# A change to a kernel

A Trainium2 kernel in Tile for eight cores. Each change is traced through the code before it is run; then its result is given, and at the end why.

## The inputs

From the reference program:

~~~python
D_MODEL = 1024
BATCH = 1
SEQ = 512
DEPTH = 2
CHUNK = 64
Q_BLOCK = 128
HEAD_DIM = 64
D_MIX = D_MODEL
A_HEADS = 6
A_LEFT_CHUNKS = 8
A_REL_MAX = 128
A_NUM_REL = CHUNK + A_REL_MAX
B_HEADS = 5
IDX_HEADS = 8
IDX_DIM = 32
TOPK_MAX = 256
C_HEADS = 5
C_Q_RANK = 384
C_KV_RANK = 256
C_NOPE = 64
C_ROPE = 32
C_V = 64
D_FF = 2816
ROPE_THETA = 10000.0
EPS = 1e-6
NEG = -1e30
A_W = A_HEADS * HEAD_DIM
B_W = B_HEADS * HEAD_DIM
C_W = C_HEADS * C_V
IN_SIZES = (A_W, A_W, A_W, B_W, B_W, B_W, IDX_HEADS * IDX_DIM, IDX_DIM, IDX_HEADS,
            C_Q_RANK, C_KV_RANK, C_ROPE)
D_IN = 3 * A_W + 3 * B_W + IDX_HEADS * IDX_DIM + IDX_DIM + IDX_HEADS + C_Q_RANK + C_KV_RANK + C_ROPE
kernel_name = "hybrid_streaming_chunkattn_dsa_mla_macaron"
_drawn_inputs = setup_float32
def setup_float32(seed: int = 0) -> dict:
    key = jax.random.key(0)
    ks = jax.random.split(key, 20)
    f32 = jnp.float32
    def nrm(k, shape, scale):
        return jax.random.normal(k, shape, f32) * scale
    def gain(k, n):
        return 1.0 + 0.02 * jax.random.normal(k, (DEPTH, n), f32)
    return {
        "x": jax.random.normal(ks[0], (BATCH, SEQ, D_MODEL), f32),
        "ffn1_norm": gain(ks[1], D_MODEL),
        "ffn1_w_gate": nrm(ks[2], (DEPTH, D_MODEL, D_FF), D_MODEL ** -0.5),
        "ffn1_w_up": nrm(ks[3], (DEPTH, D_MODEL, D_FF), D_MODEL ** -0.5),
        "ffn1_w_down": nrm(ks[4], (DEPTH, D_FF, D_MODEL), D_FF ** -0.5),
        "mix_norm": gain(ks[5], D_MODEL),
        "w_in": nrm(ks[6], (DEPTH, D_MODEL, D_IN), D_MODEL ** -0.5),
        "a_rel_bias": nrm(ks[7], (DEPTH, A_HEADS, A_NUM_REL), 0.1),
        "c_q_norm": gain(ks[8], C_Q_RANK),
        "c_kv_norm": gain(ks[9], C_KV_RANK),
        "c_w_uq": nrm(ks[10], (DEPTH, C_Q_RANK, C_HEADS * (C_NOPE + C_ROPE)), C_Q_RANK ** -0.5),
        "c_w_ukv": nrm(ks[11], (DEPTH, C_KV_RANK, C_HEADS * (C_NOPE + C_V)), C_KV_RANK ** -0.5),
        "w_out": nrm(ks[12], (DEPTH, D_MIX, D_MODEL), D_MIX ** -0.5),
        "ffn2_norm": gain(ks[13], D_MODEL),
        "ffn2_w_gate": nrm(ks[14], (DEPTH, D_MODEL, D_FF), D_MODEL ** -0.5),
        "ffn2_w_up": nrm(ks[15], (DEPTH, D_MODEL, D_FF), D_MODEL ** -0.5),
        "ffn2_w_down": nrm(ks[16], (DEPTH, D_FF, D_MODEL), D_FF ** -0.5),
        "final_norm": 1.0 + 0.02 * jax.random.normal(ks[17], (D_MODEL,), f32),
    }
def setup_float32(seed=0):
    import zlib
    import numpy as np
    out = dict(_drawn_inputs(seed))
    spreads = {}
    factors = {'ffn1_norm': 3.369,
     'mix_norm': 3.299,
     'a_rel_bias': 5.274,
     'c_q_norm': 8.0,
     'c_kv_norm': 8.0,
     'ffn2_norm': 4.291,
     'final_norm': 2.871}
    for name, (base, spread) in spreads.items():
        noise = np.random.default_rng([zlib.crc32(name.encode()), seed]).standard_normal(out[name].shape)
        drawn = base * np.exp(spread * noise) if base else spread * noise
        out[name] = __import__('jax').numpy.asarray(drawn.astype(out[name].dtype))
    for name, factor in factors.items():
        out[name] = (out[name] * factor).astype(out[name].dtype)
    return out
def setup_inputs():
    return {k: jnp.asarray(v).astype(jnp.bfloat16) for k, v in setup_float32(0).items()}
~~~

## The kernel

This version passes the check below. Parts that the changes do not touch are left out, as marked.

~~~python
import numpy as np
import ml_dtypes
import concourse.bass as bass
from concourse import mybir
F16 = mybir.dt.float16
F32 = mybir.dt.float32
BF = mybir.dt.bfloat16
ACT = mybir.ActivationFunctionType
ALU = mybir.AluOpType
AX = mybir.AxisListType
PSUM = bass.MemoryType.PSUM
G8 = [list(range(8))]
ALL = ("core_a", "core_b", "hbm")
EPS = 1e-6
NSTEP = 19
# ... lines 16 to 24 left out
def _tables():
# ... lines 26 to 61 left out
    t["ch"] = np.eye(128, dtype=np.float32).astype(np.float16)
# ... lines 63 to 71 left out
def kernel(tc, ins, outs):
    nc = tc.nc
    V, S, P, GP = nc.vector, nc.scalar, nc.tensor, nc.gpsimd
    tabs = {k: nc.inline_tensor(v, name="tab_" + k) for k, v in _tables().items()}
    from contextlib import ExitStack
    with ExitStack() as es:
        cpool = es.enter_context(tc.tile_pool(name="const", bufs=1))
        wpool = es.enter_context(tc.tile_pool(name="ffw", bufs=2))
        apool = es.enter_context(tc.tile_pool(name="atw", bufs=1))
        spool = es.enter_context(tc.tile_pool(name="sb", bufs=1))
        tpool = es.enter_context(tc.tile_pool(name="tmp", bufs=1))
        t2pool = es.enter_context(tc.tile_pool(name="tmp2", bufs=2))
        t3pool = es.enter_context(tc.tile_pool(name="tmp3", bufs=3))
        fpool = es.enter_context(tc.tile_pool(name="tmpf", bufs=5))
        ps = es.enter_context(tc.tile_pool(name="ps", bufs=6, space=PSUM))
        pm = es.enter_context(tc.tile_pool(name="pm", bufs=2, space=PSUM))
        def acc():
# ... lines 89 to 94 stand in the diff
        idb, jjb, twob, oneb = (cb[:, i * 128:(i + 1) * 128] for i in range(4))
        msel = cb[:, 512:768]
        X4 = spool.tile([128, 4, 1024], BF, name="b2")
        for h in range(2):
            nc.sync.dma_start(out=X4[:, :, h * 512:(h + 1) * 512], in_=ins["x"][0, :, h * 512:(h + 1) * 512].rearrange("(a p) c -> p a c", p=128))
        gst = cpool.tile([66, 128], BF, name="gst")
        goff = {}
        row = 0
        for nm in ("ffn1_norm", "mix_norm", "ffn2_norm", "c_q_norm", "c_kv_norm", "final_norm"):
            src = ins[nm]
            if nm == "final_norm":
                v = src[:].rearrange("(t p) -> t p", p=128)
            else:
                v = src[:, :].rearrange("l (t p) -> (l t) p", p=128)
            n = v.shape[0]
            S.dma_start(out=gst[row:row + n, :], in_=v)
            goff[nm] = (row, n // 2 if nm != "final_norm" else n)
            row += n
        cf = cpool.tile([128, 448], F32, name="cf")
        GP.dma_start(out=cf[:], in_=tabs["cf"][:, :])
        r64, r32, ii2, onef = cf[:, 0:128], cf[:, 128:256], cf[:, 256:320], cf[:, 320:448]
        idh = cpool.tile([128, 128], F16, name="idh")
# ... lines 117 to 123 left out
        def pump(n, after=None):
# ... lines 125 to 155 left out
        def plan_wo(l):
            wo = apool.tile([128, 8, 1024], BF, name="wo")
# ... lines 158 to 190 left out
        gps = pm.tile([128, 66], BF, name="sm")
# ... lines 192 to 194 left out
        def gain(nm, l):
            r0, n = goff[nm]
            return gains[:, r0 + l * n: r0 + (l + 1) * n]
# ... lines 198 to 201 left out
            tp = ps.tile([128, 512], BF, name="acc")
# ... lines 203 to 206 left out
        xT = spool.tile([128, 8, 64], F32, name="xT")
        def load_residual():
            xps = pm.tile([128, 8, 64], BF, name="sm")
# ... lines 210 to 213 left out
        mhalf = cpool.tile([64, 2], F32, name="mhalf")
        GP.memset(mhalf[:], -0.5)
        mone = cpool.tile([128, 1], F32, name="mone")
        GP.memset(mone[:], -1.0)
        rv = cpool.tile([64, 1], F32, name="rv")
        GP.memset(rv[:], 1.0)
        GR = cpool.tile([128, 8, 64], F32, name="GR")
        sq = cpool.tile([128, 8, 64], F32, name="sq")
        QD = cpool.tile([128, 2, 8, 128], F16, name="QD")
        GP.memset(QD[:], 0.0)
        QI = cpool.tile([128, 2, 8, 64], F16, name="QI")
        GP.memset(QI[:], 0.0)
        XB = cpool.tile([128, 6, 64], F32, name="XB")
        GP.memset(XB[:], 0.0)
# ... lines 228 to 230 left out
        def build_bias():
            bps = pm.tile([96, 2, 12], BF, name="sm")
            for i in range(2):
                P.transpose(bps[:, i, :], brow[:, i * 96:(i + 1) * 96], idb[0:12, 0:12])
            V.tensor_copy(bT[:], bps[:])
            ev = fpool.tile([12, 576], BF, name="f2k")
            for c0, c1 in ((0, 288), (288, 576)):
                p_ = sm()
                for i in range(2):
                    P.matmul(p_[0:12, 0:288], lhsT=bT[:, i, :], rhs=toep[:, i, c0:c1], start=(i == 0), stop=(i == 1))
                V.tensor_copy(ev[:, c0:c1], p_[0:12, 0:288])
            GP.dma_start(out=edr[:, :], in_=ev[:])
        def load_bias(l):
            bt = cpool.tile([128, 3, 512], BF, name="bias")
            base = edr[:, :]
            for t in range(3):
                for g in range(2):
                    hrow = l * 6 + 2 * t + g
                    src = bass.AP(base.tensor, hrow * 576, [[1, 64], [1, 512]])
# ... lines 250 to 256 stand in the diff
        def flat3(v4):
            return v4.rearrange("p r k t -> p r (k t)")
        def exchange(*jobs):
            with tc.collective(replica_groups=G8, shared_outs=[j[0] for j in jobs], sems=len(jobs)) as cc:
                for (o, i, kw), sem in zip(jobs, cc.sems):
                    inc = cc.remote_dma_broadcast_einops(o, i, remote_sem=sem, **kw)
                    cc.wait_inc(sem, inc, acquire=[o])
        def warm(n, after=None):
            p_ = sm()
            if after is not None:
                P.matmul(p_[0:1, 0:1], lhsT=after, rhs=after, start=True, stop=True)
            for _ in range(n):
                P.matmul(p_[:], lhsT=idb, rhs=cb[:, 0:512], start=True, stop=True)
        AG = dict(repeat="R p c -> S p R c")
        state = {}
        def start_norm(precise):
            state["hi"] = tpool.tile([128, 8, 64], F16, name="nhi8")
            state["lo"] = tpool.tile([128, 8, 64], F16, name="nlo8") if precise else None
        def norm_piece(pc):
            a, b_ = pc
            hi, lo = state["hi"], state["lo"]
            if lo is None:
                V.tensor_tensor(hi[:, a:b_, :], xT[:, a:b_, :], GR[:, a:b_, :], op=ALU.mult)
            else:
                xg = fpool.tile([128, b_ - a, 64], F32, name="f2k")
                V.tensor_tensor(xg[:], xT[:, a:b_, :], GR[:, a:b_, :], op=ALU.mult)
                S.copy(hi[:, a:b_, :], xg[:])
                V.tensor_tensor(lo[:, a:b_, :], xg[:], hi[:, a:b_, :], op=ALU.subtract)
            S.activation(sq[:, a:b_, :], xT[:, a:b_, :], ACT.Square)
        def rs_a():
            p_ = sm()
            for k in range(8):
                P.matmul(p_[0:64, 0:1], lhsT=sq[:, k, :], rhs=onef[:, 0:1], start=(k == 0), stop=(k == 7))
            vv = tpool.tile([64, 2], F32, name="nv")
            V.tensor_scalar(vv[:, 0:1], p_[0:64, 0:1], 1.0 / 1024, EPS, op0=ALU.mult, op1=ALU.add)
            V.tensor_scalar(vv[:, 1:2], vv[:, 0:1], rv[:], None, op0=ALU.mult)
            pw_ = tpool.tile([64, 2], F32, name="nrs")
            GP.tensor_tensor(pw_[:], vv[:], mhalf[:], op=ALU.pow)
            V.reciprocal(rv[:], vv[:, 0:1])
            return pw_
        def rs_b(pw_, nxt):
            dr = tpool.tile([64, 2, 64], F32, name="ndr")
            for i in range(2):
                V.tensor_scalar(dr[:, i, :], ii2[0:64, :], pw_[:, i:i + 1], None, op0=ALU.mult)
            p2_ = sm()
            P.matmul(p2_[:, 0:128], lhsT=onef[0:64, :], rhs=dr[:], start=True, stop=True)
            rc = tpool.tile([128, 2, 64], F32, name="rc")
            V.tensor_copy(rc[:], p2_[:, 0:128].rearrange("p (a b) -> p a b", b=64))
            GP.tensor_tensor(GR[:], gain(*nxt).unsqueeze(2).to_broadcast([128, 8, 64]),
                             rc[:, 0, :].unsqueeze(1).to_broadcast([128, 8, 64]), op=ALU.mult)
            return rc
        def ffn(l, which, precise, nxt, nxt_precise, npre=0, mid=None):
            wg, wu, wd = ffw[l, which]
            MS = (128, 128, 96)
# ... lines 311 to 321 left out
            def silu(f):
                M = MS[f]
                CB = CBs[0]
                gs = fpool.tile([128, 512], F32, name="f2k")
                V.tensor_tensor(gs[0:M, :], G[f][0:M, :], CB[0:M], op=ALU.mult)
                th = fpool.tile([128, 512], F32, name="f2k")
                S.activation(th[0:M, :], gs[0:M, :], ACT.Tanh, scale=0.5)
                us = fpool.tile([128, 512], F32, name="f2k")
                V.tensor_tensor(us[0:M, :], U[f][0:M, :], CB[0:M], op=ALU.mult)
                V.scalar_tensor_tensor(gs[0:M, :], th[0:M, :], 1.0, gs[0:M, :], op0=ALU.add, op1=ALU.mult)
                hi = spool.tile([128, 512], F16, name=f"ah{f}")
                if precise:
                    V.tensor_tensor(us[0:M, :], gs[0:M, :], us[0:M, :], op=ALU.mult)
                    S.copy(hi[0:M, :], us[0:M, :])
                    lo = spool.tile([128, 512], F16, name=f"al{f}")
                    V.tensor_tensor(lo[0:M, :], us[0:M, :], hi[0:M, :], op=ALU.subtract)
                    acts.append((hi, lo))
                else:
                    V.tensor_tensor(hi[0:M, :], gs[0:M, :], us[0:M, :], op=ALU.mult)
                    acts.append((hi,))
            def gates(f, ks, i):
                for w, o in ((wg, G[f]), (wu, U[f])):
                    for k in ks:
                        mm = P.matmul(o[0:MS[f], :], lhsT=w[:, k, f * 128:f * 128 + MS[f]], rhs=rhs[i][k],
                                      start=(i == 0 and k == 0), stop=(i == np_ - 1 and k == 7))
                return mm
            for f in range(3):
                G.append(acc())
                U.append(acc())
                if precise:
                    for k in range(8):
# ... lines 353 to 360 stand in the diff
                        load_residual()
                    pw_ = rs_a()
                if f == 1:
                    rc = rs_b(pw_, nxt)
                    CBt = spool.tile([128, 8, 64], F32, name="CB")
                    exchange((CBt[:], rc[:, 1, :], AG))
# ... lines 367 to 372 left out
            yp = [spool.tile([128, 4096], F16, name=f"b{2 + i}") for i in range(np_)]
            yr = [spool.tile([128, 4096], F16, name=f"b{i}") for i in range(np_)]
            ys = {}
            def down(dt, fs):
                if dt not in ys:
                    ys[dt] = acc()
                y = ys[dt]
                for f in fs:
                    for j, a in enumerate(acts[f]):
                        P.matmul(y[:], lhsT=wd[0:MS[f], f, dt * 128:(dt + 1) * 128], rhs=a[0:MS[f], :],
# ... lines 383 to 386 left out
                pc = PC[0] if dt < PC[0][1] else PC[1]
                dst = piece(yp[0], pc)[:, :, dt - pc[0], :]
                if dt % 2 == 0 or precise:
                    S.copy(dst, yv)
                else:
                    V.tensor_copy(dst, yv)
                if precise:
                    V.tensor_tensor(piece(yp[1], pc)[:, :, dt - pc[0], :], yv, dst, op=ALU.subtract)
# ... lines 395 to 404 left out
            for pc in PC:
                y = sm()
                n = 0
                w_ = (pc[1] - pc[0]) * 64
                for i in range(np_):
                    v_ = flat3(piece(yr[i], pc))
                    for r in range(8):
                        P.matmul(y[:, 0:w_], lhsT=idh[:], rhs=v_[:, r, :], start=(n == 0), stop=(n == 8 * np_ - 1))
                        n += 1
                xv = xT[:, pc[0]:pc[1], :].rearrange("p a b -> p (a b)")
                V.scalar_tensor_tensor(xv, y[:, 0:w_], 0.25, xv, op0=ALU.mult, op1=ALU.add)
                norm_piece(pc)
        def attn(l, precise, nxt):
            w, wrep, uqn, uqr, ukn, ukv = attw[l]
            hs = [state["hi"]] + ([state["lo"]] if precise else [])
            nh = len(hs)
            bias = biases[l]
            def proj(out, col):
                n = 0
                for p_ in hs:
                    for k in range(8):
                        P.matmul(out, lhsT=col(w[k]) if not isinstance(col, int) else wrep[:, k, col].rearrange("p a b -> p (a b)"), rhs=p_[:, k, :], start=(n == 0), stop=(n == 8 * nh - 1))
                        n += 1
            def cols(a, n=128):
                return lambda t: t[:, a:a + n]
            def b64(v, n):
                return v.unsqueeze(1).to_broadcast([v.shape[0], n, 64])
            def r64v(p_, n):
                return p_[:, 0:n * 64].rearrange("p (a b) -> p a b", b=64)
            def rot(x, nt, rm, ci):
                p_ = sm()
                P.matmul(p_[:, 0:nt * 64], lhsT=rm, rhs=x, start=True, stop=True)
                t1 = fpool.tile([128, 8, 64], F32, name="f2k")
                GP.tensor_tensor(t1[:, 0:nt, :], x, b64(ropet[:, ci, :], nt), op=ALU.mult)
# ... lines 439 to 450 stand in the diff
                for p_ in hs:
                    for k in range(8):
                        P.matmul(pw[64 * g:64 * g + 64, 0:8], lhsT=p_[:, k, :], rhs=w[k][:, 2400:2408],
                                 start=(n == 0), stop=(n == 8 * nh - 1))
                        n += 1
# ... lines 456 to 464 stand in the diff
            xi = fpool.tile([128, 4, 64], F32, name="f2k")
            V.tensor_tensor(xi[:], r64v(pI, 4), b64(cb_, 4), op=ALU.mult)
            t1, t2 = rot(xi[:], 4, r32, 2)
            cb8 = tpool.tile([128, 64], F32, name="cb8")
            GP.tensor_scalar(cb8[:], cb_, 0.125, None, op0=ALU.mult)
            iw = tpool.tile([128, 4], F32, name="iw")
            V.tensor_copy(iw[0:64, :], pw[0:64, 0:8:2])
            V.tensor_copy(iw[64:128, :], pw[64:128, 1:8:2])
            ri = fpool.tile([128, 4, 64], F32, name="f2k")
            V.tensor_tensor(ri[:], t1[:, 0:4, :], t2[:, 0:4, :], op=ALU.add)
            NI = 2 if precise else 1
            rh = spool.tile([128, 2, 4, 64], F16, name="al0")
            ksrc = spool.tile([128, 3, 64], F16, name="ksrc")
            S.copy(rh[:, 0], ri[:])
            S.copy(ksrc[:, 0:3:2, :], ri[:, 2:4, :])
            if precise:
                V.tensor_tensor(rh[:, 1], ri[:], rh[:, 0], op=ALU.subtract)
# ... lines 482 to 485 left out
            KX = spool.tile([128, 3072], F16, name="b2")
            KI = KX[:, 0:1536].rearrange("p (r a b) -> p r a b", r=8, a=3)
            KR = KI[:, :, 2, :]
            KL = KX[:, 1536:3072].rearrange("p (r b) -> p r b", r=8)
            exchange((KX[:, 0:1536].rearrange("p (r b) -> p r b", r=8), ksrc[:].rearrange("p a b -> p (a b)"), AG))
            for j in range(4):
# ... lines 492 to 501 stand in the diff
                sl = slice(64 * g, 64 * g + 64)
                V.tensor_tensor(QD[sl, 0, 0:3, 64 * g:64 * g + 64], pAv[sl, 0:3, :], b64(cb8[sl], 3), op=ALU.mult)
            vs = spool.tile([64, 1024], F16, name="tok")
            for c0, wc, n_ in ((0, 768, 384), (384, 1792, 320)):
                pv = sm()
                for k in range(8):
                    P.matmul(pv[0:64, 0:n_], lhsT=hs[0][:, k, :], rhs=w[k][:, wc:wc + n_], start=(k == 0), stop=(k == 7))
                S.activation(vs[:, c0:c0 + n_], pv[0:64, 0:n_], ACT.Copy, scale=cv)
            KT = spool.tile([128, 4096], F16, name="b1")
            KTa = KT[:, 0:1536].rearrange("p (r b) -> p r b", r=8)
            KTb = KT[:, 1536:4096].rearrange("p (r b) -> p r b", r=8)
            KTav = KTa.rearrange("p r (t k) -> p r t k", k=64)
            KTbv = KTb.rearrange("p r (t k) -> p r t k", k=64)
# ... lines 515 to 529 stand in the diff
            def dots(p4):
# ... lines 531 to 555 stand in the diff
            wsum(2, rl[2])
            wsum(3, rl[3])
            def bisect():
                sS = spool.tile([64, 512], F32, name="CB")
                rmx = tpool.tile([64, 1], F32, name="rmx")
                lo_ = tpool.tile([64, NSTEP + 1], F32, name="lo_")
                b_ = tpool.tile([64, NSTEP + 1], F32, name="b_")
                g_ = tpool.tile([64, NSTEP + 1], F32, name="g_")
                V.tensor_reduce(rmx[:], pS[0:64, :], axis=AX.X, op=ALU.max)
                V.tensor_reduce(lo_[:, 0:1], pS[0:64, :], axis=AX.X, op=ALU.min)
                V.tensor_tensor(sS[:], pS[0:64, :], maskt[0:64, :], op=ALU.add)
                rng = tpool.tile([64, 1], F32, name="rng")
                V.tensor_tensor(rng[:], rmx[:], lo_[:, 0:1], op=ALU.subtract)
                st = tpool.tile([64, NSTEP + 1], F32, name="steps")
                V.tensor_scalar(st[:], p2[:], rng[:], None, op0=ALU.mult)
                mB = spool.tile([64, 512], BF, name="al1")
                cnt = tpool.tile([64, NSTEP], F32, name="cnt")
# ... lines 573 to 575 left out
                for i in range(NSTEP):
                    base, off = (col(lo_, 0), col(st, 0)) if i == 0 else (col(b_, i), col(g_, i - 1))
                    V.scalar_tensor_tensor(mB[:], sS[:], base, off.to_broadcast([64, 512]), op0=ALU.subtract, op1=ALU.is_ge,
                                           accum_out=col(cnt, i))
                    if i > 0:
                        V.tensor_scalar(col(lo_, i), col(lo_, i - 1), col(g_, i - 1), None, op0=ALU.add)
                    V.tensor_scalar(col(g_, i), col(cnt, i), 127.5, col(st, i), op0=ALU.is_ge, op1=ALU.mult)
                    if i + 1 < NSTEP:
                        V.tensor_scalar(col(b_, i + 1), col(lo_, i), col(st, i + 1), None, op0=ALU.add)
                    yield g_[:, i:i + 1]
                V.tensor_tensor(col(lo_, NSTEP), col(lo_, NSTEP - 1), col(g_, NSTEP - 1), op=ALU.add)
                V.tensor_scalar(mB[:], sS[:], col(lo_, NSTEP), -1e30, op0=ALU.is_lt, op1=ALU.mult)
                got.append(mB)
            gen = bisect()
            got = []
            def bis(n):
                r = None
# ... lines 593 to 627 stand in the diff
            def scores_mm(t, last=True):
                s_ = acc()
                mm = []
                if t < 3:
                    mm.append((jjb, bias[:, t, :]))
                kt = KTav[:, :, t, :] if t < 3 else KTbv[:, :, t - 3, :]
                mm.append((QD[:, 0, t, :], kt))
                if precise and t >= 5:
                    mm.append((QD[:, 1, t, :], kt))
                    mm.append((QD[:, 0, t, :], KLv[:, :, t - 5, :]))
                if t >= 5:
                    mm.append((qr[0:KRR, 2 * t - 10:2 * t - 8, :], KR[0:KRR, :, :]))
                    mm.append((msel[0:1, 0:128] if t == 5 else msel[0:1, 128:256], maskt[0:1, :]))
                for n, (a, b_) in enumerate(mm):
                    mi = P.matmul(s_[:], lhsT=a, rhs=b_, start=(n == 0), stop=(t not in (3, 4, 5) and n == len(mm) - 1))
                banks[t] = s_
                return mi
            def smax(t):
                s_ = banks[t]
                nmx = t3pool.tile([128, 1], F32, name="nmx")
                V.tensor_reduce(nmx[:], s_[:], axis=AX.X, op=ALU.max, negate=True)
                pr = t3pool.tile([128, 512], F16, name="pr")
                den = t3pool.tile([128, 1], F32, name="den")
                S.activation(pr[:], s_[:], ACT.Exp, bias=nmx[:], accum_out=den[:])
                return pr, den
            def diag(pr, den, fast=False):
                rd = t3pool.tile([128, 1], F32, name="rd")
                if fast:
                    V.reciprocal(rd[:], den[:])
                else:
                    GP.tensor_tensor(rd[:], den[:], mone[:], op=ALU.pow)
                dg = t3pool.tile([128, 128], F16, name="dg")
                (V if fast else GP).tensor_scalar(dg[:], idh[:], rd[:], None, op0=ALU.mult)
                return pr, dg
            def transp(pr, dg):
                pt = acc()
                for b_ in range(4):
                    P.matmul(pt[:, b_ * 128:(b_ + 1) * 128], lhsT=pr[:, b_::4], rhs=dg[:], start=True, stop=True)
                pts = t2pool.tile([128, 4, 128], F16, name="pts")
                S.copy(pts[:], pt[:].rearrange("p (a b) -> p a b", b=128))
                return pts
            def values(t, pts):
                po = sm()
                for g in range(2):
                    for b_ in range(4):
                        P.matmul(po[64 * g:64 * g + 64, 0:64], lhsT=VT[:, b_, (2 * t + g) * 64:(2 * t + g + 1) * 64],
                                 rhs=pts[:, b_, 64 * g:64 * g + 64], start=(b_ == 0), stop=(b_ == 3))
                S.copy(oT[:, t, :], po[:, 0:64])
            def cproj(out, nk, col, parts):
                n = 0
                for p_ in parts:
                    for k in range(nk):
                        P.matmul(out, lhsT=col(k), rhs=p_[:, k, :], start=(n == 0), stop=(n == len(parts) * nk - 1))
# ... lines 681 to 687 stand in the diff
            cproj(pK[:, 128:192], 2, hd(ukn, 3, 2), ckv)
            pKv = r64v(pK, 3)
            S.copy(kts[64:128, 5, :], pKv[64:128, 0, :])
            S.copy(kts[:, 6:8, :], pKv[:, 1:3, :])
            if precise:
                klo = spool.tile([128, 3, 64], F16, name="klo")
# ... lines 694 to 707 stand in the diff
                         rhs=ukv[:, k, :].rearrange("p (h c) -> p h c", c=128)[:, :, 64:128], start=(k == 0), stop=(k == 1))
            vc = vs[:, 704:1024]
            S.copy(vc, pv[0:64, 0:320])
            jobs = [(KTb, kts[:, 3:8, :].rearrange("p a b -> p (a b)"), AG)]
            if precise:
                jobs.append((KL, klo[:].rearrange("p a b -> p (a b)"), AG))
                KLv = KL.rearrange("p r (t k) -> p r t k", k=64)
# ... lines 715 to 722 stand in the diff
            cproj(pQ[:, 64:128], 3, hd(uqn, 1, 2), cq)
            cproj(pQ[:, 128:192], 3, hd(uqn, 3, 2), cq)
            for g in range(2):
                sl = slice(64 * g, 64 * g + 64)
# ... lines 727 to 750 stand in the diff
            GP.tensor_tensor(qr[:, 1:6, :], t1[:, 0:5, :], t2[:, 0:5, :], op=ALU.add)
            if precise:
# ... lines 753 to 806 stand in the diff
            for t in (3, 4, 5):
                ss[t] = smax(t)
            for t in (3, 4, 5):
                ds[t] = diag(*ss[t], True)
# ... lines 811 to 834 stand in the diff
            P.transpose(yt[:, k, :], state["hi"][:, k, :], idh[:])
        pw_ = rs_a()
        yo = spool.tile([64, 1024], BF, name="tok")
        S.activation(yo[:], yt[:].rearrange("p a b -> p (a b)"), ACT.Copy, scale=pw_[:, 1:2])
        YO = spool.tile([128, 4, 1024], BF, name="b3")
        exchange((YO[:], yo[:], dict(repeat="R (a b) c -> S (R a) b c", sizes=dict(a=16, b=4))))
        nc.sync.dma_start(out=outs[0][0].rearrange("(p b) c -> p b c", b=4), in_=YO[:])
~~~

## The check

Each version is built for the chip and then run in the instruction-level simulator with its race detector on. The run must end, and the outputs must be finite and agree with the reference within bounds. A version can fail by a data race, a semaphore race, a deadlock, NaN or inf, wrong values, a read of memory that it has not written, or a refusal by the build. The simulator fills memory that was never written with NaN and refuses most reads of bytes that still belong to an earlier tile. Tile gives a tile its slot at its first write; tiles of one tag take their slots in the order in which the code first writes them, while other ready work may be reordered; a deadlock over slots is found when the kernel is built. The race detector takes semaphore waits and drains, with what follows from them, as order. Queue order serves between TensorE's matmuls and transposes, except in the row-tile case below; on another engine it does not order a compute instruction's write after an earlier compute instruction's read, whatever the distance. It also counts as data races, when nothing orders them, two engines on one PSUM bank and 32-partition quadrant, reads included; two matmuls from different row tiles of one tiling mode into one bank and quadrant; and two Pool instructions in which different Q7 cores both read or both write the same 16 partitions, the cores being counted from each operand's start partition. A wait on an engine's compute instruction covers its earlier compute instructions. Most reads of SBUF or PSUM bytes last written under another tensor's name are refused, padding included.

## Change 1, to the kernel above

~~~diff
--- before.py
+++ after.py
@@ -89,6 +89,7 @@
             return ps.tile([128, 512], F32, name="acc")
         def sm():
             return pm.tile([128, 512], F32, name="sm")
+        es.enter_context(tc.manual_schedule(engines={mybir.EngineType.PE, mybir.EngineType.Activation, mybir.EngineType.DVE}))
         pid = nc.sync.partition_id()
         cb = cpool.tile([128, 768], BF, name="cb")
         GP.dma_start(out=cb[:], in_=tabs["cb"][:, :])
@@ -250,7 +251,7 @@
                     S.dma_start(out=bt[g * 64:(g + 1) * 64, t, :], in_=src)
             GP.tensor_tensor(bt[:], bt[:], maskt[:].unsqueeze(1).to_broadcast([128, 3, 512]), op=ALU.add)
             biases[l] = bt
-        PC = ((0, 6), (6, 8))
+        PC = ((0, 5), (5, 8))
         def piece(flat, pc):
             a, b_ = pc
             return flat[:, a * 512:b_ * 512].rearrange("p (r k t) -> p r k t", r=8, t=64)
@@ -353,8 +354,8 @@
                         for i in range(2):
                             mm = gates(f, (k,), i)
                 else:
-                    mm = gates(f, range(0, 6), 0)
-                    mm = gates(f, (6, 7), 0)
+                    mm = gates(f, range(*PC[0]), 0)
+                    mm = gates(f, range(*PC[1]), 0)
                 if f == 0:
                     pump(npre, mm)
                     if precise:
@@ -439,12 +440,13 @@
                 t2 = fpool.tile([128, 8, 64], F32, name="f2k")
                 V.tensor_tensor(t2[:, 0:nt, :], r64v(p_, nt), b64(ropet[:, ci + 1, :], nt), op=ALU.mult)
                 return t1, t2
+            pw_ = rs_a()
             pI = acc()
             proj(pI[:, 0:64], cols(2112))
             proj(pI[:, 64:128], cols(2240))
-            pw_ = rs_a()
             proj(pI[:, 128:192], 0)
             proj(pI[:, 192:256], 1)
+            rc = rs_b(pw_, nxt)
             pw = acc()
             for g in range(2):
                 n = 0
@@ -456,9 +458,6 @@
             kts = spool.tile([128, 8, 64], F16, name="ah0")
             pA = acc()
             for i in (3, 4, 5):
-                proj(pA[:, i * 64:(i + 1) * 64], cols(i * 128))
-            rc = rs_b(pw_, nxt)
-            for i in (0, 1, 2):
                 proj(pA[:, i * 64:(i + 1) * 64], cols(i * 128))
             cv = pw_[:, 1:2]
             cb_ = rc[:, 1, :]
@@ -492,10 +491,13 @@
                 sl = slice(32 * j, 32 * j + 32)
                 for q_ in range(NI):
                     (V if (q_ + j) % 2 else GP).tensor_copy(QI[sl, q_, j::4, :], rh[sl, q_, 0:2, :])
-            DT = F32 if precise else F16
-            Dw = spool.tile([128, 4, 64], DT, name="al2")
+            Dw = spool.tile([128, NI, 4, 64], F16, name="al2")
             for p4 in range(4):
-                V.tensor_scalar(Dw[:, p4, :], ii2, iw[:, p4:p4 + 1], None, op0=ALU.mult)
+                V.tensor_scalar(Dw[:, 0, p4, :], ii2, iw[:, p4:p4 + 1], None, op0=ALU.mult)
+                if precise:
+                    V.scalar_tensor_tensor(Dw[:, 1, p4, :], ii2, iw[:, p4:p4 + 1], Dw[:, 0, p4, :], op0=ALU.mult, op1=ALU.subtract)
+            for i in (0, 1, 2):
+                proj(pA[:, i * 64:(i + 1) * 64], cols(i * 128))
             pAv = r64v(pA, 6)
             V.tensor_tensor(kts[:, 0:3, :], pAv[:, 3:6, :], b64(cb_, 3), op=ALU.mult)
             for g in range(2):
@@ -515,15 +517,6 @@
             VT = spool.tile([128, 4, 1024], F16, name="b0")
             TV = dict(repeat="R (a b) c -> S (R a) b c", sizes=dict(a=16, b=4))
             exchange((KTa, kts[:, 0:3, :].rearrange("p a b -> p (a b)"), AG), (VT[:, :, 0:704], vs[:, 0:704], TV))
-            pC = acc()
-            for i in range(2):
-                proj(pC[:, i * 64:(i + 1) * 64], cols(2792 + i * 128))
-            for i in range(3):
-                proj(pC[:, (2 + i) * 64:(3 + i) * 64], cols(2408 + i * 128))
-            xc = tpool.tile([128, 5, 64], F32, name="xc")
-            V.tensor_tensor(xc[:], r64v(pC, 5), b64(cb_, 5), op=ALU.mult)
-            sqc = fpool.tile([128, 5, 64], F32, name="f2k")
-            S.activation(sqc[:], xc[:], ACT.Square)
             pS = acc()
             pds = []
             terms = [(0, 0), (1, 0), (0, 1)] if precise else [(0, 0)]
@@ -531,25 +524,16 @@
                 pd = acc()
                 for n, (qa, ka) in enumerate(terms):
                     P.matmul(pd[:], lhsT=QI[:, qa, 2 * p4:2 * p4 + 2, :], rhs=KI[:, :, ka, :], start=(n == 0), stop=(n == len(terms) - 1))
-                rlu = fpool.tile([128, 512], DT, name="f2k")
-                S.activation(rlu[:], pd[:], ACT.Relu)
+                rlu = fpool.tile([128, 2, 512], F16, name="f2k")
+                S.activation(rlu[:, 0], pd[:], ACT.Relu)
+                if precise:
+                    V.scalar_tensor_tensor(rlu[:, 1], pd[:], 0.0, rlu[:, 0], op0=ALU.max, op1=ALU.subtract)
                 return rlu
             def wsum(p4, rlu):
-                P.matmul(pS[0:64, :], lhsT=Dw[:, p4, :], rhs=rlu[:], start=(p4 == 0), stop=(p4 == 3))
+                for n, (a, b_) in enumerate(terms):
+                    P.matmul(pS[0:64, :], lhsT=Dw[:, a, p4, :], rhs=rlu[:, b_], start=(p4 == 0 and n == 0),
+                             stop=(p4 == 3 and n == len(terms) - 1))
             rl = [dots(p4) for p4 in range(2)]
-            pn = sm()
-            for j, (a, b_) in enumerate(((0, 2), (2, 5))):
-                for k in range(a, b_):
-                    P.matmul(pn[0:64, j:j + 1], lhsT=sqc[:, k, :], rhs=onef[:, 0:1], start=(k == a), stop=(k == b_ - 1))
-            vc2 = tpool.tile([64, 2], F32, name="vc2")
-            V.tensor_scalar(vc2[:, 0:1], pn[0:64, 0:1], 1.0 / 256, EPS, op0=ALU.mult, op1=ALU.add)
-            V.tensor_scalar(vc2[:, 1:2], pn[0:64, 1:2], 1.0 / 384, EPS, op0=ALU.mult, op1=ALU.add)
-            rs2 = tpool.tile([64, 2], F32, name="rs2")
-            GP.tensor_tensor(rs2[:], vc2[:], mhalf[:], op=ALU.pow)
-            xg = fpool.tile([128, 5, 64], F32, name="f2k")
-            for nm, a, b_ in (("c_kv_norm", 0, 2), ("c_q_norm", 2, 5)):
-                GP.tensor_tensor(xg[:, a:b_, :], xc[:, a:b_, :], gain(nm, l).unsqueeze(2).to_broadcast([128, b_ - a, 64]), op=ALU.mult)
-            wsum(0, rl[0])
             rl.append(dots(2))
             wsum(1, rl[1])
             rl.append(dots(3))
@@ -593,35 +577,19 @@
                 for _ in range(n):
                     r = next(gen, None)
                 return r
-            bis(1)
+            bis(2)
+            pC = acc()
+            for i in range(2):
+                proj(pC[:, i * 64:(i + 1) * 64], cols(2792 + i * 128))
+            for i in range(3):
+                proj(pC[:, (2 + i) * 64:(3 + i) * 64], cols(2408 + i * 128))
+            xc = tpool.tile([128, 5, 64], F32, name="xc")
+            V.tensor_tensor(xc[:], r64v(pC, 5), b64(cb_, 5), op=ALU.mult)
+            sqc = fpool.tile([128, 5, 64], F32, name="f2k")
+            S.activation(sqc[:], xc[:], ACT.Square)
             pB = acc()
             for i, (a, n_) in enumerate(((1152, 128), (1280, 128), (1408, 64), (1472, 128), (1600, 128), (1728, 64))):
                 proj(pB[0:n_, i * 64:(i + 1) * 64], cols(a, n_))
-            bis(1)
-            dr2 = tpool.tile([64, 2, 64], F32, name="dr2")
-            for i in range(2):
-                V.tensor_scalar(dr2[:, i, :], ii2[0:64, :], rs2[:, i:i + 1], None, op0=ALU.mult)
-            pb2 = sm()
-            P.matmul(pb2[:, 0:128], lhsT=onef[0:64, :], rhs=dr2[:], start=True, stop=True)
-            ch = tpool.tile([128, 5, 64], F16, name="ch")
-            cl = tpool.tile([128, 5, 64], F16, name="cl") if precise else None
-            for j, (a, b_) in enumerate(((0, 2), (2, 5))):
-                rb = b64(pb2[:, j * 64:j * 64 + 64], b_ - a)
-                if precise:
-                    V.tensor_tensor(xg[:, a:b_, :], xg[:, a:b_, :], rb, op=ALU.mult)
-                    S.copy(ch[:, a:b_, :], xg[:, a:b_, :])
-                    GP.tensor_tensor(cl[:, a:b_, :], xg[:, a:b_, :], ch[:, a:b_, :], op=ALU.subtract)
-                else:
-                    V.tensor_tensor(ch[:, a:b_, :], xg[:, a:b_, :], rb, op=ALU.mult)
-            cparts = [ch] + ([cl] if precise else [])
-            ckv = [c_[:, 0:2, :] for c_ in cparts]
-            cq = [c_[:, 2:5, :] for c_ in cparts]
-            bis(1)
-            pBv = r64v(pB, 6)
-            V.tensor_tensor(XB[:, 0:2, :], pBv[:, 0:2, :], b64(cb8[:], 2), op=ALU.mult)
-            V.tensor_tensor(XB[0:64, 2, :], pBv[0:64, 2, :], cb8[0:64], op=ALU.mult)
-            V.tensor_tensor(XB[:, 3:5, :], pBv[:, 3:5, :], b64(cb_, 2), op=ALU.mult)
-            V.tensor_tensor(XB[0:64, 5, :], pBv[0:64, 5, :], cb_[0:64], op=ALU.mult)
             sc_, pt_ = {}, {}
             oT = spool.tile([128, 8, 64], F16, name="ah1")
             banks = {}
@@ -681,7 +649,54 @@
                         n += 1
             def hd(wt, h0, n_):
                 return lambda k: wt[:, k, h0:h0 + n_, :].rearrange("p h c -> p (h c)")
+            bis(1)
+            pn = sm()
+            for j, (a, b_) in enumerate(((0, 2), (2, 5))):
+                for k in range(a, b_):
+                    P.matmul(pn[0:64, j:j + 1], lhsT=sqc[:, k, :], rhs=onef[:, 0:1], start=(k == a), stop=(k == b_ - 1))
+            vc2 = tpool.tile([64, 2], F32, name="vc2")
+            V.tensor_scalar(vc2[:, 0:1], pn[0:64, 0:1], 1.0 / 256, EPS, op0=ALU.mult, op1=ALU.add)
+            V.tensor_scalar(vc2[:, 1:2], pn[0:64, 1:2], 1.0 / 384, EPS, op0=ALU.mult, op1=ALU.add)
+            rs2 = tpool.tile([64, 2], F32, name="rs2")
+            GP.tensor_tensor(rs2[:], vc2[:], mhalf[:], op=ALU.pow)
+            xg = fpool.tile([128, 5, 64], F32, name="f2k")
+            for nm, a, b_ in (("c_kv_norm", 0, 2), ("c_q_norm", 2, 5)):
+                GP.tensor_tensor(xg[:, a:b_, :], xc[:, a:b_, :], gain(nm, l).unsqueeze(2).to_broadcast([128, b_ - a, 64]), op=ALU.mult)
+            wsum(0, rl[0])
+            bis(1)
+            pBv = r64v(pB, 6)
+            V.tensor_tensor(XB[:, 0:2, :], pBv[:, 0:2, :], b64(cb8[:], 2), op=ALU.mult)
+            V.tensor_tensor(XB[0:64, 2, :], pBv[0:64, 2, :], cb8[0:64], op=ALU.mult)
+            V.tensor_tensor(XB[:, 3:5, :], pBv[:, 3:5, :], b64(cb_, 2), op=ALU.mult)
+            V.tensor_tensor(XB[0:64, 5, :], pBv[0:64, 5, :], cb_[0:64], op=ALU.mult)
+            t1, t2 = rot(XB[:], 6, r64, 0)
             scores_mm(0)
+            bis(1)
+            dr2 = tpool.tile([64, 2, 64], F32, name="dr2")
+            for i in range(2):
+                V.tensor_scalar(dr2[:, i, :], ii2[0:64, :], rs2[:, i:i + 1], None, op0=ALU.mult)
+            pb2 = sm()
+            P.matmul(pb2[:, 0:128], lhsT=onef[0:64, :], rhs=dr2[:], start=True, stop=True)
+            ch = tpool.tile([128, 5, 64], F16, name="ch")
+            cl = tpool.tile([128, 5, 64], F16, name="cl") if precise else None
+            for j, (a, b_) in enumerate(((0, 2), (2, 5))):
+                rb = b64(pb2[:, j * 64:j * 64 + 64], b_ - a)
+                if precise:
+                    V.tensor_tensor(xg[:, a:b_, :], xg[:, a:b_, :], rb, op=ALU.mult)
+                    S.copy(ch[:, a:b_, :], xg[:, a:b_, :])
+                    GP.tensor_tensor(cl[:, a:b_, :], xg[:, a:b_, :], ch[:, a:b_, :], op=ALU.subtract)
+                else:
+                    V.tensor_tensor(ch[:, a:b_, :], xg[:, a:b_, :], rb, op=ALU.mult)
+            cparts = [ch] + ([cl] if precise else [])
+            ckv = [c_[:, 0:2, :] for c_ in cparts]
+            cq = [c_[:, 2:5, :] for c_ in cparts]
+            sA = smax(0)
+            bis(1)
+            for g in range(2):
+                sl = slice(64 * g, 64 * g + 64)
+                nt = 3 if g == 0 else 2
+                GP.tensor_tensor(kts[sl, 3:3 + nt, :], t1[sl, 3:3 + nt, :], t2[sl, 3:3 + nt, :], op=ALU.add)
+                GP.tensor_tensor(QD[sl, 0, 3:3 + nt, 64 * g:64 * g + 64], t1[sl, 0:nt, :], t2[sl, 0:nt, :], op=ALU.add)
             pK = sm()
             cproj(pK[64:128, 0:64], 2, hd(ukn, 0, 1), ckv)
             cproj(pK[:, 64:128], 2, hd(ukn, 1, 2), ckv)
@@ -694,14 +709,6 @@
                 GP.memset(klo[0:64, 0, :], 0.0)
                 V.tensor_tensor(klo[64:128, 0, :], pKv[64:128, 0, :], kts[64:128, 5, :], op=ALU.subtract)
                 V.tensor_tensor(klo[:, 1:3, :], pKv[:, 1:3, :], kts[:, 6:8, :], op=ALU.subtract)
-            t1, t2 = rot(XB[:], 6, r64, 0)
-            sA = smax(0)
-            bis(1)
-            for g in range(2):
-                sl = slice(64 * g, 64 * g + 64)
-                nt = 3 if g == 0 else 2
-                GP.tensor_tensor(kts[sl, 3:3 + nt, :], t1[sl, 3:3 + nt, :], t2[sl, 3:3 + nt, :], op=ALU.add)
-                GP.tensor_tensor(QD[sl, 0, 3:3 + nt, 64 * g:64 * g + 64], t1[sl, 0:nt, :], t2[sl, 0:nt, :], op=ALU.add)
             pv = sm()
             for k in range(2):
                 P.matmul(pv[0:64, 0:320], lhsT=ckv[0][:, k, :],
@@ -715,8 +722,8 @@
             jobs.append((VT[:, :, 704:1024], vc, TV))
             exchange(*jobs)
             bis(1)
+            scores_mm(1)
             dA = diag(*sA)
-            scores_mm(1)
             sc = 96.0 ** -0.5
             pQ = sm()
             cproj(pQ[64:128, 0:64], 3, hd(uqn, 0, 1), cq)
@@ -727,24 +734,19 @@
                 t0 = 0 if g == 1 else 1
                 src = pQ[sl, t0 * 64:192].rearrange("p (a b) -> p a b", b=64)
                 dst = QD[sl, 0, 5 + t0:8, 64 * g:64 * g + 64]
+                S.activation(dst, src, ACT.Copy, scale=sc)
                 if precise:
-                    qf = fpool.tile([128, 3, 64], F32, name="f2k")
-                    S.activation(qf[sl, t0:3, :], src, ACT.Copy, scale=sc)
-                    GP.tensor_copy(dst, qf[sl, t0:3, :])
-                    GP.tensor_tensor(QD[sl, 1, 5 + t0:8, 64 * g:64 * g + 64], qf[sl, t0:3, :], dst, op=ALU.subtract)
-                else:
-                    S.activation(dst, src, ACT.Copy, scale=sc)
+                    V.scalar_tensor_tensor(QD[sl, 1, 5 + t0:8, 64 * g:64 * g + 64], src, sc, dst, op0=ALU.mult, op1=ALU.subtract)
+            bis(1)
             sB = smax(1)
-            bis(1)
             pR = sm()
             for h in range(5):
                 cproj(pR[:, h * 64:(h + 1) * 64], 3,
                       (lambda h_: lambda k: uqr[:, k, h_].rearrange("p a b -> p (a b)"))(h), cq)
             xr = fpool.tile([128, 5, 64], F32, name="f2k")
             S.activation(xr[:], r64v(pR, 5), ACT.Copy, scale=sc)
-            pA_ = transp(*dA)
+            bis(1)
             t1, t2 = rot(xr[:], 5, r32, 2)
-            bis(1)
             qr = spool.tile([128, 6, 64], F16, name="ah2")
             GP.memset(qr[:, 0, :], 0.0)
             KRR = 96 if precise else 32
@@ -753,54 +755,52 @@
                 rr = fpool.tile([128, 5, 64], F32, name="f2k")
                 GP.tensor_tensor(rr[32:64], t1[32:64, 0:5, :], t2[32:64, 0:5, :], op=ALU.add)
                 GP.tensor_tensor(qr[32:64, 1:6, :], rr[32:64], qr[32:64, 1:6, :], op=ALU.subtract)
+            pA_ = transp(*dA)
             scores_mm(2)
             dB = diag(*sB)
+            values(0, pA_)
             bis(1)
             sC = smax(2)
-            values(0, pA_)
             pB_ = transp(*dB)
             bis(1)
+            dC = diag(*sC)
+            values(1, pB_)
             mi = scores_mm(6)
             plan_wo(l)
             plan_ffn(l, "ffn2")
             pump(10, mi)
-            dC = diag(*sC)
             bis(2)
-            sD = smax(6)
-            values(1, pB_)
             pC_ = transp(*dC)
             scores_mm(7)
-            bis(1)
+            sD = smax(6)
+            values(2, pC_)
             dD = diag(*sD)
             bis(1)
             sE = smax(7)
-            values(2, pC_)
             pD_ = transp(*dD)
-            bis(1)
             dE = diag(*sE)
+            bis(1)
+            for t in (3, 4, 5):
+                scores_mm(t)
             values(6, pD_)
             pE_ = transp(*dE)
+            values(7, pE_)
+            def out_mm(tiles, pc):
+                pO = acc()
+                for dt in range(*pc):
+                    for t in tiles:
+                        P.matmul(pO[:, (dt - pc[0]) * 64:(dt - pc[0] + 1) * 64], lhsT=wo[:, t, dt * 128:(dt + 1) * 128], rhs=oT[:, t, :],
+                                 start=(t == tiles[0]), stop=(t == tiles[-1]))
+                return pO
             wo = attw[l][-1]
-            for t in (3, 4, 5):
-                scores_mm(t)
-            values(7, pE_)
-            def out_proj(tiles, pcs, fn):
-                for pc in pcs:
-                    pO = sm()
-                    for dt in range(*pc):
-                        for t in tiles:
-                            P.matmul(pO[:, (dt - pc[0]) * 64:(dt - pc[0] + 1) * 64], lhsT=wo[:, t, dt * 128:(dt + 1) * 128], rhs=oT[:, t, :],
-                                     start=(t == tiles[0]), stop=(t == tiles[-1]))
-                    xv = xT[:, pc[0]:pc[1], :]
-                    V.tensor_tensor(xv, xv, r64v(pO, pc[1] - pc[0]), op=ALU.add)
-                    fn(pc)
-            out_proj((0, 1, 2, 6, 7), ((0, 8),), lambda pc: None)
+            pO1 = out_mm((0, 1, 2, 6, 7), (0, 8))
             while True:
                 r = bis(1)
                 if r is None:
                     break
                 warm(2, r)
             mB = got[0]
+            V.tensor_tensor(xT[:], xT[:], r64v(pO1, 8), op=ALU.add)
             ss, ds = {}, {}
             for t in (3, 4, 5):
                 P.matmul(banks[t][:], lhsT=idb[0:64, :] if t == 5 else twob[0:64, :], rhs=mB[:], start=False, stop=True)
@@ -811,24 +811,24 @@
                 pts = transp(*ds[t])
                 values(t, pts)
             start_norm(False)
-            out_proj((3, 4, 5), PC, norm_piece)
-        def manual():
-            return tc.manual_schedule(engines={mybir.EngineType.PE, mybir.EngineType.Activation, mybir.EngineType.DVE})
+            for pc in PC:
+                pO = out_mm((3, 4, 5), pc)
+                xv = xT[:, pc[0]:pc[1], :]
+                V.tensor_tensor(xv, xv, r64v(pO, pc[1] - pc[0]), op=ALU.add)
+                norm_piece(pc)
         plan_att(0)
         def mid0():
             build_bias()
             load_bias(0)
         ffn(0, "ffn1", True, ("mix_norm", 0), True, 18, mid0)
         repl_att(0)
-        with manual():
-            attn(0, True, ("ffn2_norm", 0))
+        attn(0, True, ("ffn2_norm", 0))
         plan_ffn(1, "ffn1")
         plan_att(1)
         ffn(0, "ffn2", False, ("ffn1_norm", 1), False, 12)
         ffn(1, "ffn1", False, ("mix_norm", 1), False, 18, lambda: load_bias(1))
         repl_att(1)
-        with manual():
-            attn(1, False, ("ffn2_norm", 1))
+        attn(1, False, ("ffn2_norm", 1))
         ffn(1, "ffn2", False, ("final_norm", 0), False)
         yt = pm.tile([64, 8, 128], F16, name="sm")
         for k in range(8):
~~~

### Trace

1. Hunks in diff order.
 - `manual_schedule` for PE, Activation and DVE now covers everything after line 91. It had covered only `attn`.
 - `PC` becomes (0,5),(5,8). It cuts `yp`, `yr`, `xT`, `hi`, `lo` and the `gates` ranges.
 - In `attn`, `rs_a` moves before `pI` and `rs_b` before `pw`. The `pA` projections split, with 0..2 after `Dw`.
 - `Dw` (tag `al2`) becomes fp16 `[128, NI, 4, 64]`. `rlu` (tag `f2k`) becomes fp16 `[128, 2, 512]`. `wsum` loops over `terms`.
 - `pC`, `xc`, `sqc` move after `bis(2)`. `pn`, `vc2`, `rs2`, `xg` and `wsum(0, rl[0])` move to after `hd`.
 - `XB`, `rot`, `dr2`, `ch`, `cl` and the `kts`/`QD` writes move. `klo` loses a neighbour.
 - The `QD` low part now comes from one DVE instruction reading `pQ`.
 - `out_proj` becomes `out_mm` in tag `acc`. Its first addition waits until after bisection.

2. `PC`. The first piece spans a*512 = 0 to 2560 and the second 2560 to 4096, so `yp` of 4096 is filled exactly. The sum takes w_ = 320, then 192 columns, both within a 512-column bank. `gates` uses `range(0,5)` and `range(5,8)`, so k = 0..7 appears once each. `norm_piece` allocates 5*64*4 = 1280 bytes of a 2048-byte `f2k`. Indices close. The exchange lines in `ffn` are left out.

3. The early norm. `sq` is complete from the preceding `norm_piece`, so `rs_a` reads written bytes. `rs_b` rewrites `GR`, whose readers were those `norm_piece` calls. Tile tracks that write-after-read. `rc` is then available before `cb_ = rc[:, 1, :]`. Closed by those lines.

4. `Dw` and `rlu` legality. Precise `Dw` takes 2*4*64*2 = 1024 bytes, the same as the `al2` activation tile of 512 fp16. `rlu` takes 2*512*2 = 2048 bytes. Slice 1 of `Dw` reads slice 0, which the line above writes. Slice 1 of `rlu` reads `pd[:]` from PSUM and `rlu[:, 0]` from SBUF, hence one PSUM tensor only, as the PSUM page of the Trainium skill requires. `terms` gives (0,0),(1,0),(0,1), and both slices exist when precise; otherwise only slice 0 is used. These forms close.

5. Is the accumulation into `pS` still begun by its `start` matmul? The condition is `start=(p4 == 0 and n == 0)`, so only `wsum(0, rl[0])` opens the group. The old text had `wsum(0)` before `rl.append(dots(2))`. The diff removes that line there. What remains is:
 `rl = [dots(p4) for p4 in range(2)]`
 `rl.append(dots(2))`
 `wsum(1, rl[1])`
 `rl.append(dots(3))`
 `wsum(2, rl[2])`
 `wsum(3, rl[3])`
 The only remaining `wsum(0, rl[0])` stands after the `xg` loop, below `pC`, `pB` and `bis(1)`.

6. PE keeps program order under the manual schedule, so the trips run as follows in layer 0 (`precise`, three terms):
 - first trip: p4=1, n=0..2, start=False, stop=False;
 - middle trip: p4=2, three with start=False;
 - p4=3: three with start=False, stop=True on n=2;
 - last trip: p4=0, n=0 start=True, then two with start=False, and no stop.
 Nine of the twelve matmuls precede the one that clears the bits.

7. Does the consumer perhaps run after the last trip? `bis(2)` follows the generator's definition and starts it: `V.tensor_reduce(rmx[:], pS[0:64, :], ...)`, the minimum, and `V.tensor_tensor(sS[:], pS[0:64, :], maskt...)`. These are traced before `wsum(0)`, so they depend on p4=1..3 only. `sS` is never recomputed. The later `wsum(0)` writes a bank that nobody reads again. The p4=0 contribution is therefore absent from the scores in any case.

8. What do the start=False matmuls meet in the bank? `pS = acc()` takes one of six `ps` slots, all well used by then: the first `ffn` alone has three `G`, three `U` and eight `y` tiles under tag `acc`. Those matmuls write up to 512 columns and at least 96 partitions, so they set the bits over partitions 0..63. The Trainium skill's PSUM page states that a matmul without the first flag adds where the bit is set, and that the bits belong to physical PSUM. `pS` gets no other write first: no memset and no start matmul. So p4=1, n=0 adds onto the earlier tile's values, which is a read of bytes last written under another tile's name.

9. Could the bits be clear instead? `pI`, `pw` and `pA` write other tiles. A start matmul clears the bank's bits on the quadrants it touches, but the matmuls of an earlier tenant set the bits of the columns they write again. A tenant that covered few columns, such as `pI` with 256, would leave some clear; on a chip those columns would be overwritten and would then lack only the p4=0 term. Which slot `pS` gets cannot be fixed from the printed lines, as lines inside `ffn` are left out. Wherever bits are set, the stale read occurs; where all were clear, the scores are still wrong.

10. Deadlock over slots from the late `wsum(0)`? `rl[0]` stays live past `rl[1..3]`, `sqc` and `xg`, making six `f2k` tiles for five slots. `rl[1..3]` are released by `wsum(1..3)`, which are earlier on PE, so `xg` finds a slot. `pS` stays live over `pC` and `pB`, but `pd` tiles release theirs to ACT and DVE readers already queued, and slots come from a free pool. No cycle appears.

11. Other moved parts. `pn`, the `rot` tile and `pb2` share two `sm` slots, each read out by DVE (or DVE only for `rot`'s `t2`) before the third is needed. `XB` is written by DVE before `rot`. `ch` precedes `pK`. The new `QD[sl, 1, ...]` instruction reads `src` from PSUM and `dst` from SBUF, one PSUM tensor; `dst` is written by ACT the line above and Tile orders it. `out_mm` runs its column groups one after another in one bank, and DVE reads after all of them; this closes because finished columns are not accumulated again.

12. Weighing. The certain fault is the misplaced opening matmul of `pS`. It first shows at `wsum(1, rl[1])` in layer 0, where accumulation takes in an earlier tile's bank contents. If that accumulate were not refused, finite scores lacking one quarter of the heads would select wrong keys. The forecast is a refused stale read, with wrong values as the close second.

Verdict before the run: it reads memory that it has not written, or goes out of bounds (chance of passing: 3 in 100).

### Result

The version read memory that it had not written, or went out of bounds.

~~~text
concourse.bass_interp.WorkerFailure: Worker process crashed during simulation: 1 (exit code 1), 2 (exit code 1), 3 (exit code 1), 4 (exit code 1), 5 (exit code 1), 6 (exit code 1), 7 (exit code 1), 8 (exit code 1)
Worker 1 raised RuntimeError: Attempt to read data for psum tensor acc_909 (id: 41) accessed memory that's potentially conflicting with
- acc_629 (line 89, id: 34)
(The other workers' errors are in this exception's `raised`, and on stderr.)
~~~

## Trying a fix

Steps 5, 6 and 8 found this fault. `acc_909` is likely `pS`, met by the unopened accumulation of `wsum(1, rl[1])`, and `acc_629` likely an earlier tenant of its bank. `wsum(0, rl[0])` must return before `dots(2)`, where it opens the bank and also precedes `bisect`.

~~~diff
--- before.py
+++ after.py
@@ -535,4 +535,5 @@
                              stop=(p4 == 3 and n == len(terms) - 1))
             rl = [dots(p4) for p4 in range(2)]
+            wsum(0, rl[0])
             rl.append(dots(2))
             wsum(1, rl[1])
@@ -663,5 +664,4 @@
             for nm, a, b_ in (("c_kv_norm", 0, 2), ("c_q_norm", 2, 5)):
                 GP.tensor_tensor(xg[:, a:b_, :], xc[:, a:b_, :], gain(nm, l).unsqueeze(2).to_broadcast([128, b_ - a, 64]), op=ALU.mult)
-            wsum(0, rl[0])
             bis(1)
             pBv = r64v(pB, 6)
~~~

The first matmul into `pS` is again the one with `start=True`, the last has `stop=True`, and all twelve precede the reads in `bisect`. `rl[0]` leaves its `f2k` slot earlier, so at most four `rlu` tiles hold slots there. The open risk is a fault that the crash hid: the later moves in `attn`, the widened manual schedule and the left-out `ffn` lines with the new `PC`. The printed moves seem closed. Chance of passing: 85 in 100.

The patched version passed the check.

The run confirms that restoring `wsum(0, rl[0])` before `dots(2)` removes the refused read, and nothing hidden behind it fails the check; the patched version was not run on a chip. The patch cures the fault and gives up the later place of that one call. Moving the start flag to p4=1 would not do, as p4=0 would still come after the reader. The other hunks passed together, none tested alone. The tile names rest on left-out lines.

## Why change 1 failed

The PSUM page of the Trainium skill gives the rule for the addition: a matmul without the first flag adds where the written bit is set, and the bits belong to physical PSUM. The refusal of another tile's bytes is the checker's. Before the change, `wsum(0, rl[0])` stood ahead of `wsum(1, rl[1])` and of the reader. A chip would be harmed: `bis(2)` reduces and masks `pS` before p4=0 arrives, and stale sums may be added, with no error.

The trace in hindsight. The forecast was right, and steps 5 to 8 decided it. Step 9 left the slot and its bits open because of left-out lines; the refusal shows that bits were set where the read was made. Step 9 also counts too many set bits for a tenant such as `pI`: each of its four `proj` groups opens with a start matmul, which clears the whole bank's bits, so only the last 64 of its 256 columns keep theirs. Step 10's six `f2k` tiles are a count of names: as the step itself says, `wsum(1..3)` come earlier on PE and release `rl[1..3]`, so six are never needed together. Step 8's eight `y` tiles assume the `down` calls, which are left out. The patched version keeps the moved blocks of step 11 and passes, so no second fault is shown there.

To carry over. When a change moves one product of a PSUM accumulation, check that the matmul carrying the start flag is still the first of its group, that no start matmul into the same bank and quadrant falls inside the group, and that every product precedes the reader of the full sum.
